# A change to a kernel

A Trainium2 kernel in raw Bass. Each change is traced through the code before it is run; then its result is given, and at the end why.

## The inputs

From the reference program:

~~~python
D_MODEL = 1024
BATCH = 1
SEQ = 128
DEPTH = 2
DEC_BATCH = 1
DEC_SEQ = 512
PAST_LEN = 128
GRID_W = 64
HEAD_DIM = 64
N_HEADS_A = 8
N_KV_HEADS = 2
Q_PER_KV = N_HEADS_A // N_KV_HEADS
N_HEADS_R = 8
D_ATTN = N_HEADS_A * HEAD_DIM
D_KV = N_KV_HEADS * HEAD_DIM
D_RWKV = N_HEADS_R * HEAD_DIM
WINDOW = 128
BLOCK = 128
ROPE_BASE = 10000.0
DECAY_RANK = 64
ICLR_RANK = 64
GATE_RANK = 128
CONV_W = 3
DECAY_SCALE = 0.606531
GN_EPS = 64e-5
N_KEYS = 128
N_EXPERTS = N_KEYS * N_KEYS
PEER_HEADS = 8
PEER_TOPK = 16
D_QUERY = 256
HALF_Q = D_QUERY // 2
PEER_CHUNK = 128
N_MOD = 6
EPS = 1e-6
NEG_INF = -1e30
D_IN = D_ATTN + 2 * D_KV + 3 * D_RWKV + 2 * DECAY_RANK + 2 * ICLR_RANK + GATE_RANK
kernel_name = "hybrid_dit_swa_rwkv7_peer_step"
~~~

The reference program's inputs, by name, type and shape:

~~~text
x_prompt: float32 [1, 128, 1024]
x_sample: float32 [1, 512, 1024]
cache_k: float32 [1, 2, 128, 2, 64]
cache_v: float32 [1, 2, 128, 2, 64]
state_rwkv: float32 [1, 2, 2, 8, 64, 64]
c: float32 [1, 1024]
c_ctx: float32 [1024]
w_mod: float32 [2, 1024, 6144]
b_mod: float32 [2, 6144]
norm1: float32 [2, 1024]
norm2: float32 [2, 1024]
w_in: float32 [2, 1024, 2688]
q_norm: float32 [2, 64]
k_norm: float32 [2, 64]
sink: float32 [2, 8]
conv_rkv: float32 [2, 3, 1536]
w0: float32 [2, 2, 512]
w2: float32 [2, 2, 64, 512]
a0: float32 [2, 2, 512]
a2: float32 [2, 2, 64, 512]
g2: float32 [2, 128, 512]
k_k: float32 [2, 512]
k_a: float32 [2, 512]
r_k: float32 [2, 8, 64]
ln_x_g: float32 [2, 512]
ln_x_b: float32 [2, 512]
w_out: float32 [2, 1024, 1024]
w_query: float32 [2, 1024, 2048]
sub_keys: float32 [2, 2, 128, 128]
expert_u: float32 [2, 16384, 1024]
expert_v: float32 [2, 16384, 1024]
~~~

## The kernel

This version passes the check below. Parts that the changes do not touch are left out, as marked.

~~~python
from contextlib import ExitStack, contextmanager
import numpy as np
import concourse.bass as bass
from concourse import mybir
F32 = mybir.dt.float32
F32R = mybir.dt.float32r
BF16 = mybir.dt.bfloat16
U32 = mybir.dt.uint32
ALU = mybir.AluOpType
ACT = mybir.ActivationFunctionType
AX = mybir.AxisListType
P = 128
D = 1024
KB = D // P
CTX, LAT = 128, 512
T = CTX + LAT
TILES = T // P
HALF = T // 2
LAYERS = 2
HD = 64
HEADS = 8
D_R = 512
RB = D_R // P
IN_BLOCKS = 21
Q_BLOCKS = 16
OUT_BLOCKS = 8
W_BLOCKS = IN_BLOCKS + OUT_BLOCKS + Q_BLOCKS
Z_K, Z_V, Z_RKV, Z_WD, Z_AD, Z_GD = 4, 5, 6, 18, 19, 20
N_KEYS = 128
TOPK = 16
EPS = 1e-6
GN_EPS = 64e-5
DECAY = 0.606531
CHUNK = 64
CHUNKS = T // CHUNK
LEVELS = 6
N_MASKS = 5 + LEVELS
MIN_F32 = -3.0e38
FIRST_SEM = 110
SEGMENTS = ((0, 0, CTX), (1, CTX, T))
# ... lines 41 to 49 left out
def stage(nc, *names):
    sems = [nc.alloc_semaphore(n, num=FIRST_SEM + i) for i, n in enumerate(names)]
    with nc.Block(name="stage_" + names[0], no_gpsimd_drain=True) as block:
        yield (block, *sems)
    nc.all_engine_barrier(sems_to_clear=range(FIRST_SEM, FIRST_SEM + len(sems)))
    for sem in sems:
        nc.release_semaphore(sem)
class Names:
    pass
class Chain:
    def __init__(self, eng, sem, base=0):
        self.eng, self.sem, self.base, self.n = eng, sem, base, 0
    def __call__(self, ins):
        self.n += 1
        ins.then_inc(self.sem, 1)
        self.eng.wait_ge(self.sem, self.base + self.n)
    def mark(self, ins):
        self.n += 1
        ins.then_inc(self.sem, 1)
        return self.base + self.n
# ... lines 70 to 74 left out
def prologue(nc, s):
    CH = 4
    N = 48 // CH
    W = CH * P
    U = 3
    with ExitStack() as mem:
# ... lines 81 to 85 left out
        w_hi = mem.enter_context(nc.sbuf_tensor("mod_w_hi", [P, U, KB, W], F32R))
        w_lo = mem.enter_context(nc.sbuf_tensor("mod_w_lo", [P, U, KB, W], F32R))
        rows = mem.enter_context(nc.sbuf_tensor("mod_rows", [4, U, W], F32))
        ps = mem.enter_context(nc.psum_tensor("mod_ps", [4, U, W], F32))
        ps_t = mem.enter_context(nc.psum_tensor("mod_ps_t", [P, 48 * 4], F32))
        names = ["cond_in", "ident_in", "pv_in", "crow_in", "x_in", "const_in", "w_in0", "w_in1", "w_in2", "tanhed", "tanhed_r",
                 "silu", "crow_ready", "crow_out", "hi", "split", "done", "rows_ready", "turned", "chain"]
        with stage(nc, *["p_" + n for n in names]) as (block, *sems):
# ... lines 94 to 120 left out
            def _(act):
                def high(n):
# ... lines 123 to 125 left out
                    nc.scalar.activation(w_hi[:, n % U], w[:, n % U], ACT.Copy).then_inc(e["hi"], 1)
                def take(n):
                    act.wait_ge(e["done"], n + 1)
                    if n >= U:
                        act.wait_ge(e["turned"], n - U + 1)
                    nc.scalar.activation(rows[:, n % U], ps[:, n % U], ACT.Copy).then_inc(e["rows_ready"], 1)
# ... lines 132 to 142 left out
            def _(pe):
                def product(n):
                    pe.wait_ge(e["split"], n + 1)
# ... lines 146 to 152 left out
                def turn(n):
                    pe.wait_ge(e["rows_ready"], n + 1)
                    for c in range(CH):
                        at = 4 * (CH * n + c)
                        last = nc.tensor.matmul(ps_t[:, at:at + 4], rows[:, n % U, c * P:(c + 1) * P], s.ident[0:4, 0:4],
                                                start=True, stop=True)
                    last.then_inc(e["turned"], 1)
# ... lines 160 to 167 left out
            def _(dve):
                link = Chain(dve, e["chain"])
                def low(n):
                    dve.wait_ge(e["hi"], n + 1)
                    nc.vector.tensor_tensor(w_lo[:, n % U], w[:, n % U], w_hi[:, n % U].bitcast(F32),
                                            ALU.subtract).then_inc(e["split"], 1)
                dve.wait_ge(e["tanhed"], 1)
                link(nc.vector.tensor_scalar(tanh_c[:], tanh_c[:], 0.5, 0.5, ALU.mult, ALU.add))
# ... lines 176 to 178 left out
                nc.vector.tensor_tensor(s.silu_parts[:, :, 2:4], cond[:], s.silu_parts[:, :, 0:2].bitcast(F32),
                                        ALU.subtract).then_inc(e["silu"], 1)
# ... lines 181 to 184 left out
                link(nc.vector.tensor_scalar(tanh_r[:], tanh_r[:], 0.5, 0.5, ALU.mult, ALU.add))
                nc.vector.tensor_tensor(crow[:], crow[:], tanh_r[:], ALU.mult).then_inc(e["crow_ready"], 1)
                for n in range(3, N):
                    low(n)
                dve.wait_ge(e["pv_in"], 16)
                dve.wait_ge(e["turned"], N)
                parts = ps_t[:].rearrange("p (b h c) -> p b h c", h=2, c=2)
                link(nc.vector.tensor_tensor(s.mod[:], parts[:, :, 1, :], bcast(s.pvs("b_mod"), 2, 2), ALU.add))
                link(nc.vector.tensor_tensor(s.mod[:], s.mod[:], parts[:, :, 0, :], ALU.add))
                for gain, norm, scale in ((s.gain1, "norm1", KB), (s.gain2, "norm2", 4 * KB)):
                    link(nc.vector.tensor_scalar(gain[:], s.mod[:, scale:scale + KB, :], 1.0, None, ALU.add))
                    link(nc.vector.tensor_tensor(gain[:], gain[:], bcast(s.pvs(norm), 2, 2), ALU.mult))
def next_modulation(nc, s):
    with stage(nc, "nm_chain") as (block, chain):
        @block.vector
        def _(dve):
            link = Chain(dve, chain)
            link(nc.vector.tensor_tensor(s.mod[:], s.mod_sums[:, :, :, 0], s.mod_sums[:, :, :, 1], ALU.add))
            link(nc.vector.tensor_tensor(s.mod[:], s.mod[:], bcast(s.pvs("b_mod"), 2, 2), ALU.add))
            for gain, norm, scale in ((s.gain1, "norm1", KB), (s.gain2, "norm2", 4 * KB)):
                link(nc.vector.tensor_scalar(gain[:], s.mod[:, scale:scale + KB, :], 1.0, None, ALU.add))
# ... lines 206 to 257 stand in the diff
                low_part(KB - 1)
def matmul_split(nc, out, w_hi, w_lo, hi, lo, first, last):
    terms = ((w_hi, hi), (w_hi, lo), (w_lo, hi))
    for n, (a, b) in enumerate(terms):
        for q in range(2):
            ins = nc.tensor.matmul(out[:, q, 0:HALF], a, b[:, q * HALF:(q + 1) * HALF],
                                   start=(first and n == 0), stop=(last and n == 2))
    return ins
def mixer_input(nc, s, layer, hi, lo, cum):
    order = [Z_AD, Z_WD] + [Z_RKV + 4 + b for b in range(4)] + [Z_RKV + 8 + b for b in range(4)] + \
            [Z_RKV + b for b in range(4)] + [Z_K, 0, 1, 2, 3, Z_V, Z_GD]
    N = len(order)
    FIRST = {name: order.index(n) for name, n in (("k", Z_RKV + 4), ("v", Z_RKV + 8), ("r", Z_RKV), ("qk", Z_K))}
    z, rk = s.z, s.rkv
    value, kmod, kk = s.x[:, 4:8, :], (s.mix[:, 4:8, :], s.x[:, 0:4, :]), s.mix[:, 0:4, :]
    kka = (z[:, 10:14, :], z[:, 14:18, :])
# ... lines 274 to 278 left out
    def column(name, n):
        return s.pvs(name)[:, n:n + 1]
    def halves(ap):
        return ap.rearrange("p (q n) -> p q n", q=2)
    with ExitStack() as mem:
        def sb(name, shape, dt=F32):
            return mem.enter_context(nc.sbuf_tensor("mi_" + name, shape, dt))
        raw = sb("raw", [P, 2, KB, P])
        w_hi, w_lo = sb("w_hi", [P, 2, KB, P], F32R), sb("w_lo", [P, 2, KB, P], F32R)
        spare = sb("spare", [P, 2 * D_R + CHUNKS * (CHUNK + 1)])
        rate_w = spare[:, 0:2 * D_R].rearrange("p (w n) -> p w n", w=2)
        running = spare[:, 2 * D_R:]
        half0, one_ka = sb("half0", [P, 16]), sb("one_ka", [P, 4])
        squares = (z[:, Z_WD, :], z[:, Z_AD, :], spare[:, 0:T], spare[:, T:2 * T], z[:, Z_GD, :])
# ... lines 293 to 295 left out
        ps = mem.enter_context(nc.psum_tensor("mi_ps", [P, 2, 2, 512], F32))
# ... lines 297 to 301 left out
        with stage(nc, *["mi_" + n for n in names]) as (block, *sems):
# ... lines 303 to 305 left out
            def _(sp):
# ... lines 307 to 312 left out
                sp.dma_start(wide_k, s.d["wide"]).then_inc(e["sel_in"], 16)
                for n, name in enumerate(("a2", "w2")):
                    sp.dma_start(rate_w[:, n], s.d[name][bass.ds(layer, 1)].rearrange("a p n -> p (a n)")).then_inc(e["rate_in"], 16)
# ... lines 316 to 322 left out
                sp.dma_start(wide_q, s.d["wide"]).then_inc(e["sel_in"], 16)
                sp.wait_ge(e["bonus_out"], 16)
            @block.gpsimd
            def _(pool):
                chunks = running.rearrange("p (c t) -> p c t", c=CHUNKS)
                nc.gpsimd.memset(chunks[:, :, 1:], 1.0)
                nc.gpsimd.memset(chunks[:, :, 0:1], 0.0).then_inc(e["running"], 1)
                nc.gpsimd.memset(cum[:, 0:4, :, 0:1], 0.0).then_inc(e["running"], 1)
                nc.gpsimd.memset(cum[:, 4:8, :, CHUNK:], 0.0).then_inc(e["running"], 1)
                pool.wait_ge(e["v_turned"], TILES)
                pool.wait_ge(e["bonus"], 4)
                nc.gpsimd.memset(value, 0.0)
            @block.tensor
            def _(pe):
# ... lines 337 to 361 left out
                def summed(squares, b, n):
# ... lines 363 to 438 left out
            def _(act):
# ... lines 440 to 458 left out
                def rates_a(b):
                    act.wait_ge(e["rate_done"], b + 1)
                    for d in range(2):
                        nc.scalar.activation(halves(kmod[d][:, b, :]), side[:, d, :, 0:HALF], ACT.Tanh,
                                             bias=half0[:, 4 * d + b:4 * d + b + 1], scale=0.5).then_inc(e["rate_tanh"], 1)
# ... lines 464 to 467 left out
                def rates_c(b):
                    act.wait_ge(e["rate_done"], 4 + b + 1)
                    spans = [cum[:, 4 * d + b, :, 1 - d:1 - d + CHUNK] for d in range(2)]
                    for d in range(2):
                        nc.scalar.activation(spans[d].rearrange("p (q c) t -> p q c t", q=2),
                                             side[:, d, :, 0:HALF].rearrange("p q (c t) -> p q c t", t=CHUNK), ACT.Tanh,
                                             bias=half0[:, 8 + 4 * d + b:9 + 4 * d + b], scale=0.5).then_inc(e["rate_tanh"], 1)
# ... lines 475 to 520 left out
            def _(dve):
# ... lines 522 to 538 left out
                for n in range(N):
# ... lines 540 to 581 left out
                    if 15 <= n < 19:
                        b = n - 15
                        if b == 0:
                            dve.wait_ge(e["chain"], at)
# ... lines 586 to 588 left out
                    if n == 19:
                        dve.wait_ge(e["qk_summed"], 1)
                        v.tensor_scalar(halves(root_q), side[0:10, 0, :, 0:HALF], sel[0:10, 50:51], sel[0:10, 51:52], ALU.mult,
                                        ALU.add).then_inc(e["qk_ms"], 1)
                        dve.wait_ge(e["qk_sqrt"], 1)
                        v.reciprocal(root_q, root_q).then_inc(e["qk_root"], 1)
                for b in range(5):
                    dve.wait_ge(e["qk_wide"], b + 1)
                    block_z = halves(z[:, qk[b], :])
                    v.scalar_tensor_tensor(block_z, block_z, s.pvs("k_norm" if b == 0 else "q_norm"),
                                           side[:, 1 - b % 2, :, 0:HALF], ALU.mult, ALU.mult).then_inc(e["qk"], 1)
def attention(nc, s, layer):
    with ExitStack() as mem:
        def sb(name, shape):
            return mem.enter_context(nc.sbuf_tensor("at_" + name, shape, F32))
        rope = sb("rope", [P, 2, LAT])
        swap = sb("swap", [P, P])
        rot = sb("rot", [P, 5, LAT])
        k_tiles = sb("k_tiles", [P, 7, P])
        v_tiles = sb("v_tiles", [P, 7, P])
        ck = sb("ck", [P, P])
        cv = sb("cv", [P, P])
        with mem.enter_context(ExitStack()) as inner:
            ps = inner.enter_context(nc.psum_tensor("rope_ps", [P, 5, LAT], F32))
            ps_v = inner.enter_context(nc.psum_tensor("rope_psv", [P, 2, 4 * P], F32))
            with stage(nc, "rope_loaded", "rope_kv_out", "rope_rotated", "rope_v_ready", "rope_cos",
# ... lines 615 to 617 left out
                def _(sp):
                    for dst, src in ((rope, s.d["rope"]), (swap, s.d["swap"]),
                                     (ck, s.d["cache_k"][bass.ds(layer, 1)].rearrange("a p n -> p (a n)")),
                                     (cv, s.d["cache_v"][bass.ds(layer, 1)].rearrange("a p n -> p (a n)"))):
                        sp.dma_start(dst[:], src).then_inc(loaded, 16)
                    sp.dma_start(s.d["kv_out"][bass.ds(layer, 1)].rearrange("a p b n -> p (a b) n"),
                                 s.z[:, Z_K:Z_V + 1, 0:CTX]).then_inc(kv_out, 16)
                    sp.wait_ge(kv_out, 16)
                @block.tensor
                def _(pe):
                    pe.wait_ge(loaded, 64)
                    for b in range(5):
                        last = nc.tensor.matmul(ps[:, b, :], swap[:], s.z[:, b, CTX:T], start=True, stop=True)
                    last.then_inc(rotated, 1)
                    for m in range(TILES):
                        last = nc.tensor.transpose(ps_v[:, m // 4, (m % 4) * P:(m % 4 + 1) * P],
                                                   s.z[:, Z_V, m * P:(m + 1) * P], s.ident[:])
                    last.then_inc(v_ready, 1)
                @block.gpsimd
                def _(pool):
                    pool.wait_ge(loaded, 64)
                    pool.wait_ge(rotated, 1)
                    nc.gpsimd.tensor_tensor(s.z[:, 3:5, CTX:T], s.z[:, 3:5, CTX:T], bcast(rope[:, 0], 1, 2),
                                            ALU.mult).then_inc(cos_done, 1)
                @block.scalar
                def _(act):
                    act.wait_ge(v_ready, 1)
                    nc.scalar.activation(v_tiles[:, 0, :], ps_v[:, 0, 0:P], ACT.Copy).then_inc(v_taken, 1)
                    nc.scalar.activation(v_tiles[:, 2:5, :].rearrange("p a n -> p (a n)"), ps_v[:, 0, P:4 * P],
                                         ACT.Copy).then_inc(v_taken, 1)
                    nc.scalar.activation(v_tiles[:, 5, :], ps_v[:, 1, 0:P], ACT.Copy).then_inc(v_taken, 1)
                @block.vector
                def _(dve):
                    link = Chain(dve, chain)
                    for m in (1, 6):
                        dve_m = nc.vector.memset(k_tiles[:, m, :], 0.0)
                        link(dve_m)
                        link(nc.vector.memset(v_tiles[:, m, :], 0.0))
                    dve.wait_ge(kv_out, 16)
                    dve.wait_ge(rotated, 1)
                    link(nc.vector.tensor_tensor(rot[:], ps[:], bcast(rope[:, 1], 1, 5), ALU.mult))
                    link(nc.vector.tensor_tensor(s.z[:, 0:3, CTX:T], s.z[:, 0:3, CTX:T], bcast(rope[:, 0], 1, 3),
                                                 ALU.mult))
                    dve.wait_ge(cos_done, 1)
# ... lines 662 to 762 stand in the diff
    st = Stream()
    st.d = d
    st.tile = [m if d == 0 else TILES - 1 - m for m in range(TILES)]
    st.order = (0, 1) if d == 0 else (1, 0)
    st.kka, st.kk = s.z[:, 10 + 4 * d:14 + 4 * d, :], s.mix[:, 0:4, :]
    st.kmod = s.mix[:, 4:8, :] if d == 0 else s.x[:, 0:4, :]
    st.cum = w.cum[:, 4 * d:4 * d + 4]
    def channels(ap):
        return ap.rearrange("p (b t) -> p b t", t=P)
    def blocks(ap):
        return ap.rearrange("p (j t) -> p j t", t=CHUNK)
    def twins(ap):
        return ap.rearrange("p (j n t) -> p j n t", n=2, t=CHUNK)
    home = w.home[d]
    W = home["W"].rearrange("p (n b t) -> p n b t", n=3, t=P)
# ... lines 778 to 788 left out
    st.ps = w.ps[:, 4 * d:4 * d + 4, :]
    def mask4(k):
        return bcast(bcast(w.masks[:, d, k, :], 1, RB), 1, 2)
    st.mask4 = mask4
    st.ident = bcast(w.ident2[:], 1, HEADS)
    return st
def token(st, i):
    return slice(st.tile[i] * P, st.tile[i] * P + P)
def rwkv_scan(nc, s, w, layer):
# ... lines 798 to 803 left out
    with stage(nc, *["r%d_%s" % (d, n) for d in range(2) for n in names]) as (block, *sems):
# ... lines 805 to 807 left out
        def _(sp):
            for st in streams:
                sp.dma_start(st.init, s.d["state_in"][bass.ds(layer * 2 + st.d, 1)]
                             .rearrange("a p n -> p (a n)")).then_inc(st.e["init_in"], 16)
            for st, i in ((streams[0], 0), (streams[1], TILES - 1)):
                sp.wait_ge(st.e["st_ready"], 2 * i + 2)
                sp.dma_start(s.d["state_out"][bass.ds(layer * 2 + st.d, 1)].rearrange("a p n -> p (a n)"),
                             st.state[0]).then_inc(st.e["out_done"], 16)
            for st in streams:
                sp.wait_ge(st.e["out_done"], 16)
# ... lines 818 to 824 left out
        def _(act):
            def decays(st, i):
# ... lines 827 to 831 left out
                for dst, at, sign in ((st.W_ex, outer, -DECAY), (st.W_inv, inner, DECAY), (st.W_in, inner, -DECAY)):
                    nc.scalar.activation(dst.rearrange("p b (c t) -> p b c t", c=2), st.cum[:, :, c:c + 2, at:at + CHUNK],
                                         ACT.Exp, scale=sign).then_inc(e["w_ready"], 1)
# ... lines 835 to 840 left out
            def take_a(st, i):
                act.wait_ge(st.e["ar_done"], i + 1)
                nc.scalar.activation(st.A, st.ps[:, 2:4, :].rearrange("p c (b n k) -> p c b n k", n=2, k=CHUNK)[:, :, :, 0, :],
                                     ACT.Copy).then_inc(st.e["a_taken"], 1)
            def turned(st, i, lv):
                act.wait_ge(st.e["qt_done"], (LEVELS - 1) * i + lv)
                nc.scalar.activation(pairs(st.UT), by_head(st, 2, 0), ACT.Copy).then_inc(st.e["ut_ready"], 1)
# ... lines 848 to 1119 left out
def rwkv(nc, s, layer, cum):
    with ExitStack() as work:
        def wb(name, *shape):
            return work.enter_context(nc.sbuf_tensor("rw_" + name, [P, *shape], F32))
        w = Names()
        w.cum = cum
        w.masks, w.ident2 = wb("masks", 2, N_MASKS, 64), wb("ident2", 64)
# ... lines 1127 to 1142 left out
        w.ps = work.enter_context(nc.psum_tensor("rw_ps", [P, 8, 512], F32))
        with stage(nc, "rw_loaded") as (block, loaded):
            @block.sync
            def _(sp):
                for dst, src in ((w.masks, s.d["r_masks"]), (w.ident2, s.d["ident2"])):
                    sp.dma_start(dst[:], src).then_inc(loaded, 16)
                sp.wait_ge(loaded, 32)
        rwkv_scan(nc, s, w, layer)
def finish_mixer(nc, s, layer, hi, lo):
    y, bonus, squares, product = s.x[:, 4:8, :], s.rkv[:, 4:8, :], s.mix[:, 0:4, :], s.mix[:, 4:8, :]
    scaled, gate_g = s.z[:, 10:14, :], s.z[:, 14:18, :]
    gd, g2, root, wide = s.z[:, Z_GD, :], s.z[:, 4, 0:D_R], s.z[0:8, 18, :], s.z[0:10, 19, :]
# ... lines 1155 to 1159 left out
    def half(ap, q):
        return ap[:, q * HALF:(q + 1) * HALF]
    with ExitStack() as mem:
        raw = mem.enter_context(nc.sbuf_tensor("fm_raw", [P, U, KB, P], F32))
        w_hi = mem.enter_context(nc.sbuf_tensor("fm_w_hi", [P, U, KB, P], F32R))
        w_lo = mem.enter_context(nc.sbuf_tensor("fm_w_lo", [P, U, KB, P], F32R))
        sel = mem.enter_context(nc.sbuf_tensor("fm_sel", [P, 52], F32))
        ps = mem.enter_context(nc.psum_tensor("fm_ps", [P, 2, 2, 512], F32))
# ... lines 1168 to 1171 left out
        with stage(nc, *["fm_" + n for n in names]) as (block, *sems):
# ... lines 1173 to 1194 left out
            def _(pe):
# ... lines 1196 to 1214 left out
                def sums():
# ... lines 1216 to 1379 left out
def query_scores(nc, s, layer, hi, lo, best, best_f, u_raw, banks):
    U, N = 2, Q_BLOCKS
    with ExitStack() as mem:
        def sb(name, shape, dt=F32):
            return mem.enter_context(nc.sbuf_tensor("qry_" + name, shape, dt))
# ... lines 1385 to 1389 left out
        ps = banks[:, 0:4, :].rearrange("p (u q) n -> p u q n", u=U)
# ... lines 1391 to 1393 left out
        with stage(nc, *["qry_" + n for n in names]) as (block, *sems):
# ... lines 1395 to 1437 left out
            def _(pool):
                with pool.Fori(0, N // U) as i:
                    for u in range(U):
                        pool.wait_ge(e["hi"], i * U + (u + 1))
                        nc.gpsimd.tensor_tensor(w_lo[:, u], raw[:, u], w_hi[:, u].bitcast(F32),
                                                ALU.subtract).then_inc(e["low"], 1)
            @block.vector
            def _(dve):
                dve.sem_inc(e["sc_taken"], U)
                with dve.Fori(0, N // U - 1) as i:
                    counted = Chain(dve, e["chain"], i * 8)
                    def link(ins=None):
                        if ins is not None:
                            counted(ins)
                        nc.vector.memset(idle[:], 0.0)
                    for u in range(U):
                        dve.wait_ge(e["sc_done"], i * U + (U + u + 1))
                        nc.vector.tensor_copy(sc[:], score_ps[:, u, 0:TILES, :]).then_inc(e["sc_taken"], 1)
                        dve.wait_ge(e["sc_taken"], i * U + (U + u + 1))
                        best_keys(nc, link, sc, val[:], idx[:], best, best_f, bass.ds(i * U + u, 1))
            @block.tensor
            def _(pe):
                pe.sem_inc(e["done"], U)
                pe.sem_inc(e["sc_done"], U)
                with pe.Fori(0, N // U) as i:
                    for u in range(U):
                        pe.wait_ge(e["low"], i * U + (u + 1))
                        pe.wait_ge(e["taken"], i * U + (u + 1))
                        for kb in range(KB):
                            ins = matmul_split(nc, ps[:, u], w_hi[:, u, kb], w_lo[:, u, kb], hi[:, kb], lo[:, kb],
# ... lines 1468 to 1481 left out
        last = v.max(val[:, m, 0:8], sc[:, m, :])
# ... lines 1483 to 1485 left out
        last = v.match_replace(sc[:, m, :], val[:, m, 0:8], sc[:, m, :], MIN_F32)
    link(last)
    for m in range(TILES):
        last = v.max(val[:, m, 8:16], sc[:, m, :])
    link(last)
    for m in range(TILES):
        last = v.max_index(idx[:, m, 8:16], val[:, m, 8:16], sc[:, m, :])
# ... lines 1493 to 1495 left out
def experts(nc, s, layer, norm, query):
    H, K = HEADS, TOPK
    B, S, N = 4, 2, 16
    LEAD, ROWS, LAST_ROWS = 8, 3, 2
    CHUNKS = P // N
# ... lines 1501 to 1509 left out
    with ExitStack() as mem:
        def sb(name, shape, dt=F32):
            return mem.enter_context(nc.sbuf_tensor("tk_" + name, shape, dt))
        hi, lo = sb("h2_hi", [P, KB, T], F32R), sb("h2_lo", [P, KB, T], F32R)
# ... lines 1514 to 1519 left out
        ps = whole.enter_context(nc.psum_tensor("ex_ps", [P, 8, 512], F32))
# ... lines 1521 to 1527 left out
        top, top_i = sb("top", [P, H, K]), sb("top_i", [P, H, K], U32)
        slot_i, slot = sb("slot_i", [P, 2, H, K], U32), sb("slot", [P, 2, H, K], BF16)
        ghk = sb("ghk", [P, 3, H * K])
        den, idle = sb("den", [P, H]), sb("idle", [P, 1])
# ... lines 1532 to 1541 left out
        def sb(name, shape, dt=F32):
            return mem.enter_context(nc.sbuf_tensor("ex_" + name, shape, dt))
# ... lines 1544 to 1553 left out
    with ExitStack() as mem:
        ps_a = ps[:, 0:4, :].rearrange("p (k q) n -> p k q n", k=2)
        ps_g = ps[:, 4:6, :].rearrange("p u (t n) -> p u t n", t=B)
        ps_t = ps[:, 6, 0:3 * P].rearrange("p (k n) -> p k n", k=3)
# ... lines 1558 to 1564 left out
        with stage(nc, *["ex_" + n for n in names]) as (block, *sems):
# ... lines 1566 to 1650 left out
            def _(pe):
# ... lines 1652 to 1671 left out
                def turn(m):
                    pe.wait_ge(e["chosen"], m + 1)
                    for n in range(3):
                        last = nc.tensor.transpose(ps_t[:, n, :], ghk[:, n, :], s.ident[:])
                    last.then_inc(e["turned"], 1)
# ... lines 1677 to 1722 left out
            def _(act):
# ... lines 1724 to 1745 left out
                def take(m, n):
                    half, at = n // (P // B // 2), n % (P // B // 2)
                    act.wait_ge(e["grid_ps"], m * (P // B) + (n + 1 + S))
                    if at == 0:
                        act.wait_ge(stored[half], m * (P // PIECE * 16) + 1)
                    nc.scalar.activation(grid[:, half, :, at * B:(at + 1) * B].rearrange("p i t -> p t i"),
                                         ps_g[:, n % S], ACT.Copy).then_inc(e["taken"], 1)
# ... lines 1753 to 1880 left out
            def _(dve):
                v = nc.vector
                LINKS = 28
                def sequence(m, link):
# ... lines 1885 to 1890 left out
                    def candidates():
                        pair = row(best)
# ... lines 1893 to 1953 left out
                def tile(m, more):
                    parts = sequence(m + 1, Chain(dve, e["chain"], (m + 1) * LINKS)) if more else None
                    for c in range(CHUNKS):
                        if c < CHUNKS - 1:
                            one_hots(m, c + 1)
                        elif more:
                            dve.wait_ge(e["hot"], m * CHUNKS + CHUNKS)
                        if more:
                            parts[c]()
                            if c == CHUNKS - 1:
                                one_hots(m, c + 1)
                            modulate(m, c)
# ... lines 1966 to 1983 left out
                def turn(i, h, n):
                    for b in range(KB):
                        if b < G:
                            weigh(i + 1, 1 - h, b, n)
                        add_y(i, b)
                        if b < G:
                            low_wa(i + 1, 1 - h, b)
# ... lines 1991 to 2037 left out
def build(nc, d):
    with ExitStack() as mem:
        def sb(name, *shape):
            return mem.enter_context(nc.sbuf_tensor(name, [P, *shape], F32))
# ... lines 2042 to 2044 left out
        s.ones, s.blk, s.ident = sb("ones", P), sb("blk", P), sb("ident", P)
        s.silu_parts = mem.enter_context(nc.sbuf_tensor("silu_parts", [P, KB, 4], F32R))
        s.mod, s.gain1, s.gain2 = sb("mod", 48, 2), sb("gain1", KB, 2), sb("gain2", KB, 2)
        s.pv = sb("pv", NPV)
        s.pvs = lambda n: s.pv[:, PV[n][0]:PV[n][1]]
        s.mod_sums = sb("mod_sums", 48, 2, 2)
        prologue(nc, s)
        with nc.Fori(0, LAYERS) as layer:
            with ExitStack() as mixers:
# ... lines 2054 to 2057 left out
                with nc.sbuf_tensor("cum", [P, KB, CHUNKS, CHUNK + 1], F32) as cum:
                    with nc.sbuf_tensor("h1_hi", [P, KB, T], F32R) as hi, nc.sbuf_tensor("h1_lo", [P, KB, T], F32R) as lo:
# ... lines 2060 to 2063 left out
                with nc.sbuf_tensor("m_hi", [P, KB, T], F32R) as hi, nc.sbuf_tensor("m_lo", [P, KB, T], F32R) as lo:
# ... lines 2065 to 2070 left out
            def _(sp):
                sp.dma_start(d["x_out"], s.x[:]).then_inc(stored, 16)
                sp.wait_ge(stored, 16)
def rope_tables():
# ... lines 2075 to 2079 left out
    for f in range(HD):
        part, i = f // (2 * quarter), f % (2 * quarter)
# ... lines 2082 to 2100 left out
def rwkv_constants():
    a, b = np.arange(CHUNK)[:, None], np.arange(CHUNK)[None, :]
    masks = np.zeros((2, N_MASKS, CHUNK, CHUNK), np.float32)
    for d in range(2):
        before = (a < b) if d == 0 else (a > b)
# ... lines 2106 to 2108 left out
        masks[d, 0] = -1.0 * before
        masks[d, 1] = -1.0 * upto
        masks[d, 2] = upto
        masks[d, 3] = -1.0 * before.T
        masks[d, 4] = 0.5 * before.T + (a == b)
        masks[d, 5] = -1.0 * level(0).T
        for n in range(1, LEVELS):
            masks[d, 5 + n] = level(n).T | (a == b)
    return np.tile(masks.transpose(2, 0, 1, 3), (2, 1, 1, 1)), np.tile(np.eye(CHUNK, dtype=np.float32), (2, 1))
def layout(x):
# ... lines 2119 to 2155 left out
    sel, wide = np.zeros((P, 52), np.float32), np.zeros((10, 5 * P), np.float32)
# ... lines 2157 to 2189 left out
~~~

## The check

Each version is built for the chip and then run in the instruction-level simulator with its race detector on. The run must end, and the outputs must be finite and agree with the reference within bounds. A version can fail by a data race, a semaphore race, a deadlock, NaN or inf, wrong values, a read of memory that it has not written, or a refusal by the build. The simulator fills memory that was never written with NaN and refuses most reads of bytes that still belong to an earlier tile.

## Change 1, to the kernel above

~~~diff
--- before.py
+++ after.py
@@ -206,52 +206,72 @@
                 link(nc.vector.tensor_tensor(gain[:], gain[:], bcast(s.pvs(norm), 2, 2), ALU.mult))
 def rms_modulate(nc, s, name, gain, shift, hi, lo):
     with ExitStack() as mem:
-        sq = mem.enter_context(nc.sbuf_tensor(name + "_sq", [P, 2, T], F32))
-        r = mem.enter_context(nc.sbuf_tensor(name + "_r", [P, T], F32))
         h = mem.enter_context(nc.sbuf_tensor(name + "_h", [P, 3, T], F32))
-        ps = mem.enter_context(nc.psum_tensor(name + "_ps", [P, 2, 512], F32))
-        with stage(nc, name + "_sq_ready", name + "_summed", name + "_ms", name + "_root", name + "_h_ready",
-                   name + "_hi_ready", name + "_chain") as \
-                (block, sq_ready, summed, ms_ready, root, h_ready, hi_ready, chain):
+        total = mem.enter_context(nc.sbuf_tensor(name + "_total", [P, T], F32))
+        r = mem.enter_context(nc.sbuf_tensor(name + "_r", [P, TILES], F32))
+        sums = mem.enter_context(nc.psum_tensor(name + "_sums", [P, 512], F32))
+        wide = mem.enter_context(nc.psum_tensor(name + "_wide", [P, 2, 512], F32))
+        spare = mem.enter_context(nc.psum_tensor(name + "_spare", [P, 512], F32))
+        with stage(nc, name + "_sq_ready", name + "_added", name + "_summed", name + "_ms", name + "_root", name + "_inverse",
+                   name + "_wide_ready", name + "_h_ready", name + "_hi_ready", name + "_lo_ready") as \
+                (block, sq_ready, added, summed, ms_ready, root, inverse, wide_ready, h_ready, hi_ready, lo_ready):
             @block.scalar
             def _(act):
                 for kb in range(KB):
-                    if kb >= 2:
-                        act.wait_ge(summed, kb - 1)
-                    nc.scalar.activation(sq[:, kb % 2], s.x[:, kb], ACT.Square).then_inc(sq_ready, 1)
+                    if kb >= 3:
+                        act.wait_ge(added, max(1, kb - 3))
+                    nc.scalar.activation(h[:, kb % 3], s.x[:, kb], ACT.Square).then_inc(sq_ready, 1)
                 act.wait_ge(ms_ready, 1)
                 nc.scalar.activation(r[:], r[:], ACT.Sqrt).then_inc(root, 1)
                 for kb in range(KB):
                     act.wait_ge(h_ready, kb + 1)
-                    nc.scalar.activation(hi[:, kb], h[:, kb % 3], ACT.Copy).then_inc(hi_ready, 1)
+                    for c, a, b in SEGMENTS:
+                        last = nc.scalar.activation(hi[:, kb, a:b], h[:, kb % 3, a:b], ACT.Identity,
+                                                    bias=s.mod[:, shift + kb, c:c + 1])
+                    last.then_inc(hi_ready, 1)
             @block.tensor
             def _(pe):
+                def occupy(kb):
+                    nc.tensor.matmul(spare[:, 0:HALF], s.ones[:], s.x[:, kb, 0:HALF], start=True, stop=True)
                 for kb in range(KB):
                     pe.wait_ge(sq_ready, kb + 1)
-                    for q in range(2):
-                        last = nc.tensor.matmul(ps[:, q, 0:HALF], s.ones[:], sq[:, kb % 2, q * HALF:(q + 1) * HALF],
-                                                start=(kb == 0), stop=(kb == KB - 1))
-                    last.then_inc(summed, 1)
+                    occupy(kb)
+                pe.wait_ge(added, KB - 1)
+                for m in range(TILES):
+                    last = nc.tensor.matmul(sums[:, m:m + 1], total[:, m * P:(m + 1) * P], s.ones[:, 0:1], start=True, stop=True)
+                last.then_inc(summed, 1)
+                pe.wait_ge(inverse, 1)
+                for m in range(TILES):
+                    out = wide[:, 0, 0:P] if m == 0 else wide[:, 1, (m - 1) * P:m * P]
+                    last = nc.tensor.matmul(out, r[:, m:m + 1].broadcast_to([P, P]), s.ident[:], start=True, stop=True)
+                last.then_inc(wide_ready, 1)
+                for kb in range(KB):
+                    pe.wait_ge(h_ready, kb + 1)
+                    for _ in range(2):
+                        occupy(kb)
             @block.vector
             def _(dve):
-                link = Chain(dve, chain)
-                dve.wait_ge(summed, KB)
-                nc.vector.tensor_scalar(r[:].rearrange("p (q n) -> p q n", q=2), ps[:, :, 0:HALF],
-                                        1.0 / D, EPS, ALU.mult, ALU.add).then_inc(ms_ready, 1)
+                v, link = nc.vector, Chain(dve, added)
+                for kb in range(1, KB):
+                    dve.wait_ge(sq_ready, kb + 1)
+                    link(v.tensor_tensor(total[:], h[:, 0] if kb == 1 else total[:], h[:, kb % 3], ALU.add))
+                dve.wait_ge(summed, 1)
+                v.tensor_scalar(r[:], sums[:, 0:TILES], 1.0 / D, EPS, ALU.mult, ALU.add).then_inc(ms_ready, 1)
                 dve.wait_ge(root, 1)
-                link(nc.vector.reciprocal(r[:], r[:]))
-                split = []
+                v.reciprocal(r[:], r[:]).then_inc(inverse, 1)
+                dve.wait_ge(wide_ready, 1)
                 def low_part(kb):
                     dve.wait_ge(hi_ready, kb + 1)
-                    split.append(link.mark(nc.vector.tensor_tensor(lo[:, kb], h[:, kb % 3], hi[:, kb].bitcast(F32),
-                                                                   ALU.subtract)))
+                    for c, a, b in SEGMENTS:
+                        last = v.scalar_tensor_tensor(lo[:, kb, a:b], h[:, kb % 3, a:b], s.mod[:, shift + kb, c:c + 1],
+                                                      hi[:, kb, a:b].bitcast(F32), ALU.add, ALU.subtract)
+                    last.then_inc(lo_ready, 1)
                 for kb in range(KB):
                     if kb >= 3:
-                        dve.wait_ge(chain, split[kb - 3])
-                    link(nc.vector.tensor_tensor(h[:, kb % 3], s.x[:, kb], r[:], ALU.mult))
+                        dve.wait_ge(lo_ready, kb - 2)
                     for c, a, b in SEGMENTS:
-                        last = nc.vector.tensor_scalar(h[:, kb % 3, a:b], h[:, kb % 3, a:b], gain[:, kb, c:c + 1],
-                                                       s.mod[:, shift + kb, c:c + 1], ALU.mult, ALU.add)
+                        last = v.scalar_tensor_tensor(h[:, kb % 3, a:b], s.x[:, kb, a:b], gain[:, kb, c:c + 1],
+                                                      wide[:, c, 0:b - a], ALU.mult, ALU.mult)
                     last.then_inc(h_ready, 1)
                     if kb >= 1:
                         low_part(kb - 1)
@@ -662,101 +682,128 @@
                     link(nc.vector.tensor_tensor(s.z[:, 0:5, CTX:T], s.z[:, 0:5, CTX:T], rot[:], ALU.add))
                     link(nc.vector.tensor_copy(k_tiles[:, 0, :], s.z[:, Z_K, 0:CTX]))
                     link(nc.vector.tensor_copy(k_tiles[:, 2:6, :].rearrange("p a n -> p (a n)"), s.z[:, Z_K, CTX:T]))
-        mask = sb("mask", [P, 4 * P])
-        qs = sb("qs", [P, 4, P])
-        ks = sb("ks", [P, 3 * P])
-        vs = sb("vs", [P, 3, P])
-        sm = sb("sm", [P, HEADS, 4 * P])
+        SLOTS, PART = 3, HEADS // 2
+        N = 2 * TILES
+        mask = rot[:].rearrange("p a n -> p (a n)").rearrange("p (m n) -> p m n", m=TILES)
+        sm = sb("sm", [P, SLOTS, PART, 4 * P])
         pt = sb("pt", [P, 4, 4 * P])
-        top = sb("top", [P, HEADS])
-        sink_e = sb("sink_e", [P, HEADS])
-        den = sb("den", [P, HEADS])
+        top, sink_e, den = (sb(name, [P, N, PART]) for name in ("top", "sink_e", "den"))
         ps_s = mem.enter_context(nc.psum_tensor("at_ps_s", [P, 4, 4 * P], F32))
         ps_t = mem.enter_context(nc.psum_tensor("at_ps_t", [P, 2, 4 * P], F32))
-        ps_o = mem.enter_context(nc.psum_tensor("at_ps_o", [P, 4, P], F32))
-        head_halves = (slice(0, 4), slice(4, 8))
-        with nc.Fori(0, TILES) as m:
-            with stage(nc, "at_mask", "at_staged", "at_scores", "at_masked", "at_top", "at_exp",
-                       "at_probs", "at_pt_ready", "at_pt_taken", "at_out", "at_chain") as \
-                    (block, mask_in, staged, scores, masked, top_ready, exped, probs, pt_ready, pt_taken, out_ready,
-                     chain):
-                @block.sync
-                def _(sp):
-                    sp.dma_start(mask[:], s.d["masks"][bass.ds(m, 1)].rearrange("a p n -> p (a n)")).then_inc(mask_in, 16)
-                def half(n):
-                    return slice((n % 2) * HD, (n % 2) * HD + HD)
-                def values(pe, p):
-                    pe.wait_ge(pt_taken, 2 * p + 2)
+        ps_o = mem.enter_context(nc.psum_tensor("at_ps_o", [P, 2, 4, P], F32))
+        with stage(nc, "at_mask", "at_scores", "at_masked", "at_negated", "at_top", "at_exp", "at_den", "at_inverse",
+                   "at_probs", "at_pt_ready", "at_pt_taken", "at_out", "at_out_taken") as \
+                (block, mask_in, scores, masked, negated, top_ready, exped, den_ready, inverse, probs, pt_ready, pt_taken,
+                 out_ready, out_taken):
+            @block.sync
+            def _(sp):
+                sp.dma_start(mask, s.d["masks"].rearrange("m p n -> p m n")).then_inc(mask_in, 16)
+            def half(n):
+                return slice((n % 2) * HD, (n % 2) * HD + HD)
+            def tile(part):
+                return slice(part // 2 * P, part // 2 * P + P)
+            @block.tensor
+            def _(pe):
+                def score(part):
+                    m = part // 2
+                    for p in (2 * (part % 2), 2 * (part % 2) + 1):
+                        g = 8 * m + 2 * p
+                        if g >= 4:
+                            pe.wait_ge(masked, g - 2)
+                        for n in (2 * p, 2 * p + 1):
+                            nc.tensor.matmul(ps_s[:, n % 4, 0:3 * P], s.z[half(n), p, tile(part)],
+                                             k_tiles[half(n), m:m + 3, :].rearrange("p a n -> p (a n)"), start=True, stop=True)
+                        for n in (2 * p, 2 * p + 1):
+                            nc.tensor.matmul(ps_s[:, n % 4, 3 * P:4 * P], s.z[half(n), p, tile(part)], ck[half(n), :],
+                                             start=True, stop=True).then_inc(scores, 1)
+                def turn(part, p):
+                    for n in (2 * p, 2 * p + 1):
+                        g = 4 * part + n % 4
+                        pe.wait_ge(probs, g + 1)
+                        if g >= 2:
+                            pe.wait_ge(pt_taken, g - 1)
+                        for k in range(4):
+                            last = nc.tensor.transpose(ps_t[:, n % 2, k * P:(k + 1) * P],
+                                                       sm[:, part % SLOTS, n % 4, k * P:(k + 1) * P], s.ident[:])
+                        last.then_inc(pt_ready, 1)
+                def values(pair):
+                    m, p = pair // 4, pair % 4
+                    pe.wait_ge(pt_taken, 2 * pair + 2)
+                    if m >= 2:
+                        pe.wait_ge(out_taken, 2 * m - 2)
                     for k in range(4):
                         for n in (2 * p, 2 * p + 1):
-                            v_k = (vs[:, k, :] if k < 3 else cv[:])[:, half(n)]
-                            ins = nc.tensor.matmul(ps_o[half(n), p, :], v_k, pt[:, n % 4, k * P:(k + 1) * P],
+                            v_k = (v_tiles[:, m + k, :] if k < 3 else cv[:])[:, half(n)]
+                            ins = nc.tensor.matmul(ps_o[half(n), m % 2, p, :], v_k, pt[:, n % 4, k * P:(k + 1) * P],
                                                    start=(k == 0), stop=(k == 3))
                             if k == 3:
                                 ins.then_inc(out_ready, 1)
-                @block.tensor
-                def _(pe):
-                    pe.wait_ge(staged, 1)
-                    for p in range(HEADS // 2):
-                        if p >= 2:
-                            pe.wait_ge(masked, 2 * p - 2)
-                        for n in (2 * p, 2 * p + 1):
-                            nc.tensor.matmul(ps_s[:, n % 4, 0:3 * P], qs[half(n), p, :], ks[half(n), :], start=True,
-                                             stop=True)
-                        for n in (2 * p, 2 * p + 1):
-                            nc.tensor.matmul(ps_s[:, n % 4, 3 * P:4 * P], qs[half(n), p, :], ck[half(n), :],
-                                             start=True, stop=True).then_inc(scores, 1)
-                    for p in range(HEADS // 2):
-                        for n in (2 * p, 2 * p + 1):
-                            pe.wait_ge(probs, n + 1)
-                            if n >= 2:
-                                pe.wait_ge(pt_taken, n - 1)
-                            for k in range(4):
-                                last = nc.tensor.transpose(ps_t[:, n % 2, k * P:(k + 1) * P],
-                                                           sm[:, n, k * P:(k + 1) * P], s.ident[:])
-                            last.then_inc(pt_ready, 1)
-                        if p:
-                            values(pe, p - 1)
-                    values(pe, HEADS // 2 - 1)
-                @block.vector
-                def _(dve):
-                    link = Chain(dve, chain)
-                    nc.vector.tensor_copy(qs[:], s.z[:, 0:4, bass.ds(m * P, P)])
-                    nc.vector.tensor_copy(ks[:], k_tiles[:].rearrange("p a n -> p (a n)")[:, bass.ds(m * P, 3 * P)])
-                    nc.vector.tensor_copy(vs[:], v_tiles[:, bass.ds(m, 3), :]).then_inc(staged, 1)
-                    dve.wait_ge(mask_in, 16)
-                    for n, hs in enumerate(head_halves):
-                        for h in range(hs.start, hs.stop):
-                            dve.wait_ge(scores, h + 1)
-                            nc.vector.tensor_tensor_reduce(sm[:, h, :], ps_s[:, h % 4, :], mask[:], 1.0,
-                                                           s.pvs("sink")[:, h:h + 1], ALU.add, ALU.max,
-                                                           top[:, h:h + 1]).then_inc(masked, 1)
-                        dve.wait_ge(masked, hs.stop)
-                        link(nc.vector.tensor_scalar(top[:, hs], top[:, hs], -1.0, None, ALU.mult))
-                        nc.vector.tensor_tensor(sink_e[:, hs], s.pvs("sink")[:, hs], top[:, hs],
-                                                ALU.add).then_inc(top_ready, 1)
-                    for n, hs in enumerate(head_halves):
-                        dve.wait_ge(exped, (n + 1) * (HEADS // 2 + 1))
-                        link(nc.vector.tensor_tensor(den[:, hs], den[:, hs], sink_e[:, hs], ALU.add))
-                        link(nc.vector.reciprocal(den[:, hs], den[:, hs]))
-                        for h in range(hs.start, hs.stop):
-                            nc.vector.tensor_scalar(sm[:, h, :], sm[:, h, :], den[:, h:h + 1], None,
-                                                    ALU.mult).then_inc(probs, 1)
-                    dve.wait_ge(out_ready, HEADS)
-                    nc.vector.tensor_copy(s.z[:, 0:4, bass.ds(m * P, P)], ps_o[:])
-                @block.scalar
-                def _(act):
-                    for n, hs in enumerate(head_halves):
-                        act.wait_ge(top_ready, n + 1)
-                        nc.scalar.activation(sink_e[:, hs], sink_e[:, hs], ACT.Exp).then_inc(exped, 1)
-                        for h in range(hs.start, hs.stop):
-                            nc.scalar.activation(sm[:, h, :], sm[:, h, :], ACT.Exp, bias=top[:, h:h + 1],
-                                                 accum_out=den[:, h:h + 1]).then_inc(exped, 1)
-                    for h in range(HEADS):
-                        act.wait_ge(pt_ready, h + 1)
-                        if h >= 4:
-                            act.wait_ge(out_ready, h - 3)
-                        nc.scalar.activation(pt[:, h % 4, :], ps_t[:, h % 2, :], ACT.Copy).then_inc(pt_taken, 1)
+                score(0)
+                for part in range(N):
+                    if part + 1 < N:
+                        score(part + 1)
+                    for q in range(2):
+                        turn(part, 2 * (part % 2) + q)
+                        if part or q:
+                            values(2 * part + q - 1)
+                values(2 * N - 1)
+            @block.vector
+            def _(dve):
+                v = nc.vector
+                def front(part):
+                    sink = s.pvs("sink")[:, PART * (part % 2):PART * (part % 2) + PART]
+                    if part >= SLOTS:
+                        dve.wait_ge(pt_ready, 4 * (part - SLOTS) + 4)
+                    for h in range(PART):
+                        dve.wait_ge(scores, 4 * part + h + 1)
+                        v.tensor_tensor_reduce(sm[:, part % SLOTS, h, :], ps_s[:, h, :], mask[:, part // 2, :], 1.0,
+                                               sink[:, h:h + 1], ALU.add, ALU.max, top[:, part, h:h + 1]).then_inc(masked, 1)
+                    dve.wait_ge(masked, 4 * part + 4)
+                    v.tensor_scalar(top[:, part], top[:, part], -1.0, None, ALU.mult).then_inc(negated, 1)
+                    dve.wait_ge(negated, part + 1)
+                    v.tensor_tensor(sink_e[:, part], sink, top[:, part], ALU.add).then_inc(top_ready, 1)
+                def back(part):
+                    dve.wait_ge(exped, 5 * part + 5)
+                    v.tensor_tensor(den[:, part], den[:, part], sink_e[:, part], ALU.add).then_inc(den_ready, 1)
+                    dve.wait_ge(den_ready, part + 1)
+                    v.reciprocal(den[:, part], den[:, part]).then_inc(inverse, 1)
+                    dve.wait_ge(inverse, part + 1)
+                    for h in range(PART):
+                        v.tensor_scalar(sm[:, part % SLOTS, h, :], sm[:, part % SLOTS, h, :], den[:, part, h:h + 1], None,
+                                        ALU.mult).then_inc(probs, 1)
+                def take(part):
+                    p = 2 * (part % 2)
+                    dve.wait_ge(out_ready, 4 * part + 4)
+                    v.tensor_copy(s.z[:, p:p + 2, tile(part)], ps_o[:, part // 2 % 2, p:p + 2, :]).then_inc(out_taken, 1)
+                dve.wait_ge(mask_in, 16)
+                front(0)
+                for part in range(N):
+                    if part + 1 < N:
+                        front(part + 1)
+                    back(part)
+                    if part:
+                        take(part - 1)
+                take(N - 1)
+            @block.scalar
+            def _(act):
+                def exponents(part):
+                    act.wait_ge(top_ready, part + 1)
+                    nc.scalar.activation(sink_e[:, part], sink_e[:, part], ACT.Exp).then_inc(exped, 1)
+                    for h in range(PART):
+                        nc.scalar.activation(sm[:, part % SLOTS, h, :], sm[:, part % SLOTS, h, :], ACT.Exp,
+                                             bias=top[:, part, h:h + 1], accum_out=den[:, part, h:h + 1]).then_inc(exped, 1)
+                def copies(part):
+                    for h in range(PART):
+                        g = 4 * part + h
+                        act.wait_ge(pt_ready, g + 1)
+                        if g >= 4:
+                            act.wait_ge(out_ready, g - 3)
+                        nc.scalar.activation(pt[:, h, :], ps_t[:, h % 2, :], ACT.Copy).then_inc(pt_taken, 1)
+                exponents(0)
+                for part in range(N):
+                    if part + 1 < N:
+                        exponents(part + 1)
+                    copies(part)
 class Stream:
     pass
 def rwkv_stream(nc, s, w, d):
~~~

### Trace

1. Hunks in order. `rms_modulate`: squares go into `h` (3 slots), DVE sums them into `total`, PE writes `sums` (1 bank), `wide` (2) and `spare` (1), and `r` shrinks to `[P, TILES]`; ten semaphores. `attention`: the `Fori` over tiles becomes 10 unrolled parts, `mask` becomes a view of `rot`, `sm` gets 3 slots of 4 heads, `ps_o` becomes two banks indexed by `m % 2`, and `take(part)` evacuates half a tile; thirteen semaphores.

2. Squares. `act.wait_ge(added, max(1, kb - 3))` guards slot `kb % 3`. Add 1 reads slots 0 and 1 (`added`=1); add k reads square k (`added`=k). Square 3 overwrites square 0 and needs 1; square 4 overwrites square 1 and needs 1; square 5 needs 2; square 7 needs 4. The waits give 1, 1, 2, 4. `Chain` waits after each add, so `total` is never read early.

3. Sums. TILES = 640/128 = 5. `pe.wait_ge(added, KB - 1)` is 7, the last add. Each matmul contracts `total[:, m*P:(m+1)*P]` with a ones column and gives 128 token sums in column m. Every one has start=True and none accumulates, so clearing the bank's bits harms nothing. DVE reads `sums` after `summed`; PE meanwhile waits at `inverse`.

4. Does `wide` overflow a bank? m=0 fills `wide[:, 0, 0:128]`; m=1..4 fill columns 0..511 of `wide[:, 1]`. The output is sum_k r[k,m]·ident[k,j] = r[j,m], as needed. Segment c reads `wide[:, c, 0:b-a]`, 128 and 512 columns. Later `occupy` calls write only `spare`, a different bank from what DVE reads.

5. Modulation. `h = x*gain*wide`, `hi = Identity(h + mod)`, `lo = (h + mod) - hi`: the same value as x·r·gain + shift, split. Each `scalar_tensor_tensor` has at most one PSUM tensor. Slot reuse at kb=3 waits `lo_ready` 1, and `low_part(0)` itself waited `hi_ready`, so ACT's read is done as well. At kb=7 the wait is 5, which covers kb=4. `low_part` for 0..kb-2 has been issued by then, so no wait is on a later DVE instruction.

6. Space. In `rms_modulate`, SBUF falls (7680 bytes removed, 2580 added); PSUM rises from 2 to 4 banks. In `attention`, the removed buffers plus `pt` were 31840 bytes and are now 33248, a growth of 1408. Attention's own buffers total about 56 KB, below the roughly 72 KB that `mixer_input` holds with its `hi` and `lo` beside `cum`. PSUM is 4+2+2 = 8 banks, and other stages allocate all 8 (`rw_ps`, `ex_ps`), so nothing persistent should sit there. The call sites are left out.

7. `mask` view: `rot` is 5×512 = 2560 floats and becomes `[P, 5, 512]`. The last user of `rot` is a linked add in the previous stage, followed by the barrier; `dve.wait_ge(mask_in, 16)` precedes the first read. The thirteen names match the thirteen unpacked ones.

8. Scores. For part 1, p=2 gives g=4, wait `masked` 2: banks 0 and 1 were read by heads 0 and 1. p=3 gives g=6, wait 4. The last part 9 has g=36 and 38, waits 34 and 36. Both row tiles write different banks (`n % 4`). `front` waits `scores` 4·part+h+1, which the second matmul of each head increments.

9. `sm` slots: part 3 reuses slot 0 after `pt_ready` 4, the last transpose of part 0; part 9 waits 28. `ps_t` bank g%2 waits `pt_taken` g-1. `pt` slot g%4 waits `out_ready` g-3. These hold for g=4, g=7 and g=39. `den`, `top` and `sink_e` are separate for each part, and every DVE read after a DVE write has a semaphore wait.

10. Cycle of waits? DVE runs front0, front1, back0, front2, back1, take0, front3. PE runs score0, score1, turn0, values(0), score2, turn, values(1), turn, values(2). front2 needs score2, which needs only `masked` from front1 and `pt_taken` 2. ACT's g=6 copy needs `out_ready` 3, from values(1), which needs `pt_taken` 4. values(8) needs `out_taken` 2, from take(1), issued two parts earlier. No cycle appears.

11. Queries: `take(part)` overwrites `s.z[:, p:p+2, tile(part)]`, exactly what `score(part)` read. DVE has waited those `scores`, and no other part reads that region.

12. Is `ps_o` safe by bank? `[P, 2, 4, P]` fp32 gives 4·128·4 = 2048 bytes per `m % 2`: one bank holds all four pairs of a tile. Parts 0 and 1 both use bank 0. `take(0)` waits only `out_ready` 4, after pairs 0 and 1, then copies `ps_o[:, 0, 0:2, :]`, all 128 partitions. PE next does turn(1, 3) and values(2), writing `ps_o[half(n), 0, 2, :]`: the same bank and quadrants, other columns.

13. What could order values(2) after take(0)? It waits `pt_taken` 6, and the turn before it waits `probs` up to 8. The probs come from back(1), which stands ahead of take(0) on DVE. `out_taken` is waited only under `if m >= 2`. ACT's copies of heads 4 and 5 need `out_ready` 1 and 2, not a take. Nothing orders the two accesses.

14. Consequence. The Trainium skill's PSUM page states that a TensorE write and a VectorE read of one bank × quadrant collide even at disjoint columns, and that guarding goes by bank, not address. values(2) also opens with start=True, which acts on the whole bank's written bits while the copy may run. The removed code had `dve.wait_ge(out_ready, HEADS)` before its copy, closing exactly this. The pattern repeats for take(2)/values(6), up to take(8)/values(18). Odd takes are safe: the next tile uses the other bank, and m+2 waits `out_taken`.

15. Weighing: arithmetic, slots and waits elsewhere close. The one open place is the half-tile evacuation of a bank PE still fills. The bytes are disjoint, so a detector that goes by address alone would let it through. One that goes by bank, or counts the start flag as touching the bank, would report it. The forecast is a PSUM bank conflict between `take(0)` and `values(2)`.

Verdict before the run: it fails with a data race (chance of passing: 42 in 100).

### Result

The version failed with a data race.

~~~text
PsumBankConflict: PSUM bank conflict (core 0): DVE READ(at_ps_o) and the earlier PE WRITE(at_ps_o) both use PSUM bank 6, partitions 0-31, and nothing orders them: the earlier instruction is PE instruction #1465 and engine DVE is only synchronized with PE instructions through #1452.
Prior Instruction I-2760 :  PE Matmult out=[dt.float32@at_ps_o_set+256:[[1024, 64], [1, 128]]] in=[dt.float32@at_pt_set+256:[[2048, 128], [1, 128]], dt.float32@at_v_tiles_set+256:[[896, 128], [1, 64]]] start_tensor_calc=False stop_tensor_calc=False tile_size=(128, 64) tile_position=(0, 0) 
Current Instruction I-3249 : DVE TensorCopy wait:S[at_out]>=4 out=[dt.float32@z_set:[[13440, 128], [640, 2], [1, 128]]] in=[dt.float32@at_ps_o_set:[[1024, 128], [1, 256]]]  update:S[at_out_taken]++1
~~~

## Trying a fix

Steps 12 to 14 found this. The DVE read is `take(0)` with `at_out>=4`; PE #1465 is a `values(2)` matmul at `at_ps_o` offset 256, in the same bank 6. A repair must keep each part's pairs in its own bank and guard reuse by part.

~~~diff
--- before.py
+++ after.py
@@ -728,12 +728,12 @@
                         last.then_inc(pt_ready, 1)
                 def values(pair):
-                    m, p = pair // 4, pair % 4
+                    m, p, part = pair // 4, pair % 4, pair // 2
                     pe.wait_ge(pt_taken, 2 * pair + 2)
-                    if m >= 2:
-                        pe.wait_ge(out_taken, 2 * m - 2)
+                    if part >= 2:
+                        pe.wait_ge(out_taken, part - 1)
                     for k in range(4):
                         for n in (2 * p, 2 * p + 1):
                             v_k = (v_tiles[:, m + k, :] if k < 3 else cv[:])[:, half(n)]
-                            ins = nc.tensor.matmul(ps_o[half(n), m % 2, p, :], v_k, pt[:, n % 4, k * P:(k + 1) * P],
+                            ins = nc.tensor.matmul(ps_o[half(n), part % 2, p, :], v_k, pt[:, n % 4, k * P:(k + 1) * P],
                                                    start=(k == 0), stop=(k == 3))
                             if k == 3:
@@ -775,5 +775,5 @@
                     p = 2 * (part % 2)
                     dve.wait_ge(out_ready, 4 * part + 4)
-                    v.tensor_copy(s.z[:, p:p + 2, tile(part)], ps_o[:, part // 2 % 2, p:p + 2, :]).then_inc(out_taken, 1)
+                    v.tensor_copy(s.z[:, p:p + 2, tile(part)], ps_o[:, part % 2, p:p + 2, :]).then_inc(out_taken, 1)
                 dve.wait_ge(mask_in, 16)
                 front(0)
~~~

While `take(k)` reads bank k % 2, PE can write only part k+1's other bank; part k+2 waits `out_taken` k+1, which counts `take(k)`. The new wait could close a cycle, but `take(k)` stands before `back(k+2)` on DVE and its own wait needs only `values(2k+1)`, which PE issues before `turn(k+2, ...)`. PSUM size is unchanged. A fault later in the program could still be hidden, yet the other banks' waits close, so a pass is likely. Chance of passing: 88 in 100.

The patched version passed the check.

The run confirms that the bank conflict is gone and no new wait deadlocks; the patched version was not run on a chip. The patch cures the fault and keeps the half-tile copies. `values(4)` now waits for `take(0)`, where the first such wait stood at `values(8)`. That adds little: the turns of part 2, ahead of `values(4)` on PE, already wait `probs` from `back(2)`, which stands behind `take(0)` on DVE. The text before the patch says that a repair must give each part its own bank; that is too strict, since a copy of the whole tile after all eight of its heads would also be ordered. The bank index and the new wait passed together, so neither is proven alone.

## Why change 1 failed

Between two engines, a PSUM bank is guarded as a whole within each quadrant, so disjoint columns give no protection; the Trainium skill's PSUM page states it and the race detector applied it. Before the change, `dve.wait_ge(out_ready, HEADS)` held the copy until all eight heads were written. On a chip an overlap raises `PSUM_COLLISION` (status 1004) and reads mostly return wrong data. How often the two would overlap there was not run.

The trace in hindsight. The forecast was right. Steps 12 and 13 decided it, and the message names the pair that they give.

One step is false. Step 10 says score2 "needs only `masked` from front1 and `pt_taken` 2". On the PE queue it also stands behind turn(0, 1), whose head g=3 waits `probs` 4 from back(0). That is ahead of front(2) on DVE, so there is still no cycle.

Step 6 leans on left-out call sites for space. The run got past the build and into attention, and the patched version passed with the same allocations, which settles that doubt. The message settles step 15's question of whether the detector goes by bank.

To carry over. When a PSUM evacuation is split into smaller pieces, check that every access by another engine to the same bank and quadrants is ordered before or after each piece, not only the accesses to the columns it copies.
